# A change to a kernel

A Trainium2 kernel in Tile. Each change is traced through the code before it is run; then its result is given, and at the end why.

## The inputs

From the reference program:

~~~python
D_MODEL = 1024
BATCH = 1
SEQ = 128
DEPTH = 2
DEC_BATCH = 1
DEC_SEQ = 512
PAST_LEN = 128
GRID_W = 64
POS_BASE = 10000.0
EPS = 1e-6
N_MOD = 9
D_FF = 2816
N_HEADS_A = 16
HEAD_DIM_A = 64
D_INNER_A = N_HEADS_A * HEAD_DIM_A
N_GROUPS_A = 2
D_STATE = 128
CONV_A = 5
SSD_CHUNK = 128
D_XBC = D_INNER_A + 2 * N_GROUPS_A * D_STATE
POOL_WINDOWS = (2, 4, 8, 16)
N_POOL_GROUPS = len(POOL_WINDOWS)
POOL_GROUP_DIM = 128
D_POOL = N_POOL_GROUPS * POOL_GROUP_DIM
D_IN_EVEN = D_INNER_A + D_XBC + 2 * N_HEADS_A + D_POOL
D_OUT_EVEN = D_INNER_A + D_POOL
N_HEADS_C = 8
MLP_CHUNK = 128
D_C = 1024
HEAD_DIM_C = D_C // N_HEADS_C
D_D = 1024
CONV_D = 31
D_IN_ODD = 2 * D_C + 2 * D_D
D_OUT_ODD = D_C + D_D
N_EVEN = (DEPTH + 1) // 2
N_ODD = DEPTH // 2
kernel_name = 'hybrid_ssd_pool_gmlp_conformer_diffusion_step'
_first_inputs = setup_inputs
_narrow_inputs = setup_inputs
~~~

The reference program's inputs, by name, type and shape:

~~~text
x_prompt: float32 [1, 128, 1024]
x_sample: float32 [1, 512, 1024]
c: float32 [1, 1024]
state_ssd: float32 [1, 1, 2, 16, 64, 128]
c_ctx: float32 [1024]
w_mod: float32 [2, 1024, 9216]
b_mod: float32 [2, 9216]
norm_g: float32 [2, 3, 1024]
ffn_w_gate: float32 [2, 2, 1024, 2816]
ffn_w_up: float32 [2, 2, 1024, 2816]
ffn_w_down: float32 [2, 2, 2816, 1024]
ev_w_in: float32 [1, 1024, 3104]
ev_conv_w: float32 [1, 5, 1536]
ev_conv_b: float32 [1, 1536]
ev_dt_bias: float32 [1, 2, 16]
ev_a_log: float32 [1, 2, 16]
ev_d_skip: float32 [1, 16]
ev_ssd_norm_g: float32 [1, 1024]
ev_pool_w: float32 [1, 4, 128, 128]
ev_pool_scale: float32 [1, 512]
ev_w_out: float32 [1, 1536, 1024]
od_w_in: float32 [1, 1024, 4096]
od_v_ln_g: float32 [1, 1024]
od_v_ln_b: float32 [1, 1024]
od_sp_w: float32 [1, 8, 128, 128]
od_sp_b: float32 [1, 8, 128]
od_dw_w: float32 [1, 31, 1024]
od_dw_b: float32 [1, 1024]
od_cn_g: float32 [1, 1024]
od_cn_b: float32 [1, 1024]
od_w_out: float32 [1, 2048, 1024]
final_norm_g: float32 [1024]
~~~

## The kernel

This version passes the check below. Parts that the changes do not touch are left out, as marked.

~~~python
from contextlib import ExitStack
import numpy as np
import concourse.bass as bass
import concourse.bacc as bacc
import concourse.tile as tile
from concourse import mybir
from concourse.bass_utils import run_bass_kernel_spmd
F32 = mybir.dt.float32
F32R = mybir.dt.float32r
AF = mybir.ActivationFunctionType
ALU = mybir.AluOpType
PSUM = bass.MemoryType.PSUM
P = 128
D = 1024
KC = 8
T = 640
TH = 320
NP_TOK = 128
NCH = 5
DFF = 2816
NJ = 22
DEPTH = 2
# ... lines 23 to 28 stand in the diff
CONV_A = 5
CONV_D = 31
A, B = 0, 1
SL = (slice(0, TH), slice(TH, T))
SEGS = (((0, 128, 1), (128, 320, 0)), ((320, 640, 0),))
CV = {}
_o = 0
for _n, _w in (("b_mod", 2 * 72), ("norm_g", 2 * 3 * 8), ("final_g", 8), ("ev_cw", 5 * 12), ("ev_cb", 12),
               ("ssd_g", 8), ("pool_s", 4), ("dskip", 8), ("dw_w", 31 * 8), ("dw_b", 8), ("cn_g", 8),
               ("cn_b", 8), ("vln_g", 8), ("vln_b", 8)):
    CV[_n] = _o
    _o += _w
NCV = _o
def build(tc, ap):
    nc = tc.nc
# ... lines 44 to 56 stand in the diff
            return f"{p}_{uid[0]}"
# ... lines 58 to 70 stand in the diff
            return pspool.tile([P, cols], F32, tag="ps", name=nm("ps"))
        cv = cpool.tile([P, NCV], F32, name="cv")
        cst = cpool.tile([P, 3, P], F32, name="cst")
        ident, tri_le, tri_ge = cst[:, 0, :], cst[:, 1, :], cst[:, 2, :]
# ... lines 75 to 77 left out
        mod = cpool.tile([P, DEPTH, NMOD, KC, 2], F32, name="mod")
# ... lines 79 to 81 left out
        def cvc(name, i):
            o = CV[name] + i
            return cv[:, o:o + 1]
# ... lines 85 to 89 left out
        for L in range(DEPTH):
# ... lines 91 to 118 left out
                    add_unit(("ood", m), ap["woo"][m, :, 8 * P:16 * P], 8, 128)
            ffn_units(1)
        loaded = {}
        wpos = [0]
# ... lines 123 to 132 stand in the diff
        def prefetch(i):
            while wpos[0] < len(plan) and wpos[0] <= i:
                load_unit(plan[wpos[0]])
                wpos[0] += 1
        index = {k: i for i, k in enumerate(plan)}
        def W(key):
            prefetch(index[key] + LOOK)
            return loaded[key]
        mst = {}
        def open_mod():
            mst["ctx"] = ExitStack()
            mst["pool"] = mst["ctx"].enter_context(tc.tile_pool(name=nm("modw"), bufs=1, side="right",
                                                                reuse_waits="tile"))
            mst["crow"] = [mst["pool"].tile([P, D], F32, tag=f"crow{i}", name=nm("crow")) for i in range(2)]
            for i, t in enumerate(mst["crow"]):
                nc.scalar.dma_start(out=t, in_=ap["cc"][i].partition_broadcast(P))
# ... lines 149 to 158 stand in the diff
        items = mod_items()
        done = set()
        def mod_item(L, idx, c):
            w = mst["pool"].tile([P, D], F32, tag="wm", name=nm("wm"), bufs=2)
            nc.sync.dma_start(out=w, in_=ap["wm"][L, idx * KC + c])
            for cond in range(2):
                junk = mst["pool"].tile([P, D], mybir.dt.bfloat16, tag="junk", name=nm("junk"), bufs=1)
                V.tensor_tensor_reduce(out=junk, in0=w, in1=mst["crow"][cond], scale=1.0,
# ... lines 167 to 170 left out
                V.tensor_scalar(out=m, in0=m, scalar1=1.0, scalar2=cvc("norm_g", (L * 3 + idx // 3) * 8 + c),
                                op0=ALU.add, op1=ALU.mult)
# ... lines 173 to 184 left out
        def mcol(L, idx, c, cond):
            return mod[:, L, idx, c, cond:cond + 1]
        x = [slab() for _ in range(KC)]
        acc = [None, None]
        def stats(H, src):
            sq = tmp()
            S.activation(out=sq, in_=src, func=AF.Square)
            if acc[H] is None:
                acc[H] = sq
            else:
                V.tensor_add(acc[H], acc[H], sq)
        def finish(H):
            ps = psum()
            TE.matmul(ps[:, :TH], lhsT=ones_d, rhs=acc[H], start=True, stop=True)
            rs = tmp()
            S.activation(out=rs, in_=ps[:, :TH], func=AF.Sqrt, bias=eps_t)
            V.reciprocal(rs, rs)
            acc[H] = None
            return rs
# ... lines 204 to 220 stand in the diff
            TE.matmul(ps, lhsT=wl, rhs=xh, start=False, stop=stop)
        def run_units(H, keys, hnh, hnl, kouter=False, mid=None):
            pss = []
            ws = []
            for key in keys:
                ws.append(W(key))
                pss.append(psum())
            def one(i, k):
                wh, wl = ws[i]
                m = units[keys[i]][2]
                mm3(pss[i][:m, :TH], wh[:, k, :], wl[:, k, :], hnh[k][:, SL[H]], hnl[k][:, SL[H]], k == 0, k == 7)
            if kouter:
                for k in range(8):
                    for i in range(len(keys)):
                        one(i, k)
                    if mid and k in mid:
                        mid[k]()
            else:
                for i in range(len(keys)):
                    for k in range(8):
                        one(i, k)
            return pss
# ... lines 243 to 247 left out
        def out_task(H, m, key, sh, sl, L, gidx, last):
            wh, wl = W(key)
            n = len(sh)
            ps = psum()
            for k in range(n):
                mm3(ps[:, :TH], wh[:, k, :], wl[:, k, :], sh[k][:, SL[H]], sl[k][:, SL[H]], k == 0, k == n - 1)
            x_update(H, m, ps, L, gidx)
            if last:
                stats(H, x[m][:, SL[H]])
        def out_phase(keys, sh, sl, L, gidx, last, nxt=None, lag=3):
# ... lines 258 to 263 left out
            for i in range(8 + lag):
                if i < 8:
                    seq.append((A, i))
                if i >= lag:
                    seq.append((B, i - lag))
            ra = None
            for (H, m) in seq:
# ... lines 271 to 279 stand in the diff
            hnh = [None] * KC
# ... lines 281 to 296 stand in the diff
            hh, hl = {}, {}
            def post(H, j, pg, pu):
                if j not in hh:
                    hh[j] = slab(F32R, "p")
                    hl[j] = slab(F32R, "p")
                sg = tmp()
# ... lines 303 to 317 stand in the diff
                        pg, pu = run_units(H, keys[j], hnh, hnl)
                        post(H, j, pg, pu)
                    pump(3 if (L, f) == (0, 0) else 2)
                if gi < len(GROUPS) - 1:
                    need_mod(L, ig)
                    out_phase([("d", L, f, gi, m) for m in range(8)], [hh[j] for j in range(j0, j1)],
                              [hl[j] for j in range(j0, j1)], L, ig, False)
            def last(nxt):
                j0, j1 = GROUPS[-1]
                out_phase([("d", L, f, len(GROUPS) - 1, m) for m in range(8)], [hh[j] for j in range(j0, j1)],
                          [hl[j] for j in range(j0, j1)], L, ig, True, nxt)
            return last
        def c5(t):
            return t.rearrange("p (c t) -> p c t", t=P)
        def psum5():
            return ((psum(), 0, 3), (psum(), 3, 5))
        def ps5_at(ps, c, rows=slice(0, P)):
            t, c0, _ = ps[0] if c < 3 else ps[1]
            return t[rows, (c - c0) * P:(c - c0 + 1) * P]
        def even(prev):
            first = [("ei", "dt"), ("ei", 0), ("ei", 1), ("ei", 2)]
# ... lines 339 to 345 stand in the diff
            def pad_tile(n, zeros):
                t = ph.tile([P, n], F32, tag="s", name=nm("pad"))
                for a, b in zeros:
                    G.memset(t[:, a:b], 0.0)
                return t
            def fill(H, ps, pad, p0, s0):
                o = SL[H].start
                for (a, b, cond) in SEGS[H]:
# ... lines 354 to 356 left out
            bc = {}
            xs = {}
            z = {}
            def conv_post(H, u, ps):
                if H == A:
                    pads[u] = pad_tile(646, ((0, 2), (130, 132), (644, 646)))
                fill(H, ps, pads[u], 2, 132)
                if H == A:
                    return
                pad = pads.pop(u)
                ci = u + 8 if u < 4 else u - 4
                ac = ph.tile([P, 642], F32, tag="s", name=nm("cacc"))
                V.tensor_scalar(out=ac, in0=pad[:, 0:642], scalar1=cvc("ev_cw", ci), scalar2=cvc("ev_cb", ci),
                                op0=ALU.mult, op1=ALU.add)
                for i in range(1, CONV_A):
                    V.scalar_tensor_tensor(out=ac, in0=pad[:, i:i + 642], scalar=cvc("ev_cw", i * 12 + ci), in1=ac,
                                           op0=ALU.mult, op1=ALU.add)
                o = slab(F32, "p")
                S.activation(out=o[:, 0:128], in_=ac[:, 0:128], func=AF.Silu)
                S.activation(out=o[:, 128:640], in_=ac[:, 130:642], func=AF.Silu)
                if u < 4:
                    bc[u] = o
                else:
                    xs[u - 4] = o
            pooled = {}
            yph, ypl = {}, {}
            def pool_post(H, u, ps):
# ... lines 384 to 391 left out
                lo, hi = 0, 664
                sh = 1
                for step in range(g + 1):
                    nx = ph.tile([P, 664], F32, tag="s", name=nm("pl"))
                    if step == 0:
                        V.tensor_add(nx[:, 1:664], pad[:, 0:663], pad[:, 1:664])
                        lo, hi = 1, 664
                    else:
                        V.tensor_add(nx[:, lo + sh:hi - sh], cur[:, lo:hi - 2 * sh], cur[:, lo + 2 * sh:hi])
                        lo, hi = lo + sh, hi - sh
# ... lines 402 to 409 left out
            def pool_mm(g):
                yph[g] = slab(F32R)
                ypl[g] = slab(F32R)
                for H in (A, B):
                    ps = psum()
                    TE.matmul(ps[:, :TH], lhsT=poolw[:, g, :], rhs=pooled[g][:, SL[H]], start=True, stop=True)
                    t = tmp()
                    S.activation(out=t, in_=ps[:, :TH], func=AF.Copy, scale=cvc("pool_s", g))
                    split(t, yph[g][:, SL[H]], ypl[g][:, SL[H]])
            poolw = big("poolw", [P, 4, P])
            nc.scalar.dma_start(out=poolw, in_=ap["poolw"].rearrange("p (g d) -> p g d", d=P))
            hrow = big("hrow", [P, 2, 32])
            nc.scalar.dma_start(out=hrow, in_=ap["hrow"][0].partition_broadcast(P))
            sel0 = big("sel0", [64, 32])
            nc.scalar.dma_start(out=sel0, in_=ap["sel"])
            sel = big("sel", [64, 32], F32R)
            V.tensor_copy(sel, sel0)
# ... lines 427 to 433 stand in the diff
            wst = big("wst", [P, NCH, 32])
            rows = big("rows", [64, T], F32R)
            def dt_post(H, ps):
                S.copy(dtr[:, SL[H]], ps[:32, :TH])
            def dt_chain():
                ps = psum()
                pv = ps[:, :160].rearrange("p (c h) -> p c h", h=32)
# ... lines 441 to 447 stand in the diff
                V.scalar_tensor_tensor(out=e, in0=v, scalar=-1.0, in1=v, op0=ALU.mult, op1=ALU.max)
                S.activation(out=e, in_=e, func=AF.Exp, scale=-1.0)
                V.tensor_scalar(out=s, in0=e, scalar1=2.0, scalar2=None, op0=ALU.add)
                V.reciprocal(s, s)
                V.tensor_mul(s, s, e)
                V.tensor_mul(s2, s, s)
                V.tensor_scalar(out=q, in0=s2, scalar1=1.0 / 17.0, scalar2=None, op0=ALU.mult)
                for kk in range(7, 0, -1):
                    V.scalar_tensor_tensor(out=q, in0=q, scalar=1.0 / (2 * kk + 1), in1=s2, op0=ALU.add, op1=ALU.mult)
                V.scalar_tensor_tensor(out=q, in0=q, scalar=1.0, in1=s, op0=ALU.add, op1=ALU.mult)
                V.tensor_scalar(out=v, in0=v, scalar1=0.0, scalar2=None, op0=ALU.max)
# ... lines 459 to 465 stand in the diff
                G.memset(ab, 0.0)
                V.tensor_copy(af[:, :, 0:16], a[:, :, 0:16])
                V.tensor_copy(ab[:, :, 16:32], a[:, :, 16:32])
                pc = psum()
                pv = pc[:, :160].rearrange("p (c h) -> p c h", h=32)
                TE.matmul(pc[:, :160], lhsT=tri_le, rhs=af.rearrange("p c h -> p (c h)"), start=True, stop=False)
                TE.matmul(pc[:, :160], lhsT=tri_ge, rhs=ab.rearrange("p c h -> p (c h)"), start=False, stop=True)
                pt = psum()
# ... lines 474 to 485 left out
                for t, c0, c1 in pr:
                    n = (c1 - c0) * P
                    S.copy(rows[0:32, c0 * P:c1 * P], t[0:32, :n])
                    V.tensor_sub(rows[32:64, c0 * P:c1 * P], t[0:32, :n], rows[0:32, c0 * P:c1 * P])
            btok = {}
            sle, sge = {}, {}
            def b_chain(g):
# ... lines 493 to 499 stand in the diff
                ps = psum5()
# ... lines 501 to 507 stand in the diff
                        V.tensor_mul(c5(dst)[:, c0:c1, :], c5(t[:, :n * P]),
                                     tri[:, None, :].to_broadcast([P, n, P]))
            dt_post(A, pa[0])
            for i in range(3):
                conv_post(A, i, pa[1 + i])
            pb = run_units(B, first, hnh, hnl, kouter=True)
# ... lines 514 to 557 stand in the diff
                        TE.matmul(p[:, i * P:(i + 1) * P], lhsT=btok[g][:, c * P:(c + 1) * P],
                                  rhs=xw[:, c * P:(c + 1) * P], start=True, stop=True)
                    pst.append(p)
                fin = ph.tile([P, 2, P], F32, tag="fin", name=nm("fin"), bufs=1)
                for d in range(2):
                    S.copy(fin[:, d, :], pst[d][:, 0:P])
                nc.sync.dma_start(out=ap["ns"][:, :, j * P:(j + 1) * P].rearrange("d n q -> n d q"), in_=fin)
                for i in range(3):
                    for e in range(2):
# ... lines 567 to 637 stand in the diff
                out_phase([("eoa", m) for m in range(8)], yah, yal, 0, 5, True, nxt)
            return last
        def odd(prev):
            first = [("oga", 0), ("ogg", 0), ("oga", 1), ("ogg", 1)]
            hnh, hnl, pa = boundary(first, 1, 4, 3, prev)
# ... lines 643 to 645 left out
            ph = state["pool"]
            def big(name, shape, dt=F32):
                return ph.tile(shape, dt, tag=name, name=nm(name), bufs=1)
# ... lines 649 to 698 left out
            pb = run_units(B, first, hnh, hnl, kouter=True)
# ... lines 700 to 713 left out
            for q in range(2):
                pv = [psum() for _ in range(NCH)]
                for kp in range(4):
                    wh, wl = W(("ov", q, kp))
# ... lines 718 to 750 left out
            for j in range(8):
                us = []
                for H in (A, B):
                    pu, = run_units(H, [("ou", j)], hnh, hnl)
# ... lines 755 to 775 left out
            for H in (A, B):
# ... lines 777 to 785 left out
                rs = finish(H)
                for j in range(8):
                    t = tmp()
                    V.scalar_tensor_tensor(out=t, in0=co[j][:, SL[H]], scalar=cvc("cn_g", j), in1=rs,
                                           op0=ALU.mult, op1=ALU.mult)
                    S.activation(out=t, in_=t, func=AF.Silu, bias=cvc("cn_b", j))
                    split(t, ydh[j][:, SL[H]], ydl[j][:, SL[H]])
# ... lines 793 to 817 stand in the diff
        pv = odd(pv)
        pv = ffn(1, 1, pv)
        def final(H, rs):
            for c in range(KC):
                t = tmp()
                V.scalar_tensor_tensor(out=t, in0=x[c][:, SL[H]], scalar=cvc("final_g", c), in1=rs,
                                       op0=ALU.mult, op1=ALU.mult)
# ... lines 825 to 831 left out
def constants():
# ... lines 833 to 836 left out
    cst = np.concatenate([eye, le, ge], axis=1)
    sel = np.concatenate([np.eye(32, dtype=f), np.eye(32, dtype=f)], axis=0)
# ... lines 839 to 843 left out
    colp = np.concatenate([np.sin(ac), np.cos(ac)], axis=1).astype(f)
    posr = np.ascontiguousarray(rowp.T.reshape(4, P, 8).transpose(1, 0, 2).reshape(P, 32))
    posc = np.ascontiguousarray(colp.T.reshape(4, P, GRID_W).transpose(1, 0, 2).reshape(P, 4 * GRID_W))
    pinv = np.zeros((4, T), f)
    for gi, win in enumerate(POOL_WINDOWS):
        for o, n in ((0, NP_TOK), (NP_TOK, T - NP_TOK)):
            t = np.arange(n)
# ... lines 851 to 857 stand in the diff
    r = {}
    xt = np.concatenate([i["x_prompt"][0], i["x_sample"][0]], axis=0).T
    r["xT"] = c(xt.reshape(KC, P, T).transpose(1, 0, 2))
    for k, n in (("wg", "ffn_w_gate"), ("wu", "ffn_w_up")):
        r[k] = c(i[n].reshape(DEPTH, 2, KC, P, NJ, P).transpose(0, 1, 4, 3, 2, 5).reshape(DEPTH, 2, NJ, P, D))
    r["wd"] = c(i["ffn_w_down"].reshape(DEPTH, 2, NJ, P, KC, P).transpose(0, 1, 4, 3, 2, 5)
                .reshape(DEPTH, 2, KC, P, NJ * P))
# ... lines 865 to 869 left out
    r["wei"] = blocks(np.concatenate([bb, bx, zz, bp], axis=1))
    r["wdt"] = c(bd.reshape(KC, P, 32).transpose(1, 0, 2).reshape(P, 256))
    r["weo"] = blocks(i["ev_w_out"][0])
    w = i["od_w_in"][0]
    r["woi"] = blocks(np.concatenate([w[:, 0:1024], w[:, 2048:4096]], axis=1))
# ... lines 875 to 880 stand in the diff
        chunk_cols(i["ev_conv_w"][0]), chunk_cols(i["ev_conv_b"][0]), chunk_cols(i["ev_ssd_norm_g"][0]),
        chunk_cols(i["ev_pool_scale"][0]), chunk_cols(np.repeat(i["ev_d_skip"][0], 64)),
        chunk_cols(i["od_dw_w"][0]), chunk_cols(i["od_dw_b"][0]), chunk_cols(i["od_cn_g"][0]),
        chunk_cols(i["od_cn_b"][0]), chunk_cols(i["od_v_ln_g"][0]), chunk_cols(i["od_v_ln_b"][0])], axis=1))
    r["hrow"] = c(np.stack([i["ev_dt_bias"][0].reshape(32), i["ev_a_log"][0].reshape(32)], axis=0)[None])
    r["poolw"] = c(i["ev_pool_w"][0].transpose(1, 0, 2).reshape(P, 512))
    r["spw"] = c(i["od_sp_w"][0].transpose(2, 0, 1).reshape(P, 1024))
# ... lines 888 to 904 left out
~~~

## The check

Each version is built for the chip and then run in the instruction-level simulator with its race detector on. The run must end, and the outputs must be finite and agree with the reference within bounds. A version can fail by a data race, a semaphore race, a deadlock, NaN or inf, wrong values, a read of memory that it has not written, or a refusal by the build. The simulator fills memory that was never written with NaN and refuses most reads of bytes that still belong to an earlier tile. Tile gives a tile its slot at its first write; tiles of one tag take their slots in the order in which the code first writes them, while other ready work may be reordered; a deadlock over slots is found when the kernel is built.

## Change 1, to the kernel above

~~~diff
--- before.py
+++ after.py
@@ -23,6 +23,9 @@
 NMOD = 9
 NH = 16
 EPS = 1e-6
+WB = 11
+RB = 3
+PE_TAPS = 4
 GRID_W = 64
 GROUPS = ((0, 8), (8, 15), (15, 22))
 POOL_WINDOWS = (2, 4, 8, 16)
@@ -44,13 +47,13 @@
     V, S, TE, G = nc.vector, nc.scalar, nc.tensor, nc.gpsimd
     ctx = ExitStack()
     with ctx:
-        ctx.enter_context(tc.manual_schedule(engines={mybir.EngineType.PE, mybir.EngineType.SP}))
+        ctx.enter_context(tc.manual_schedule(engines={mybir.EngineType.PE}))
         cpool = ctx.enter_context(tc.tile_pool(name="consts", bufs=1))
         wpool = ctx.enter_context(tc.tile_pool(name="weights", bufs=1))
         spool = ctx.enter_context(tc.tile_pool(name="slabs", bufs=24))
         tpool = ctx.enter_context(tc.tile_pool(name="temps", bufs=8))
         pspool = ctx.enter_context(tc.tile_pool(name="psum", bufs=8, space=PSUM))
-        state = {"pool": None, "ctx": None}
+        state = {"pool": None, "ctx": None, "raw": None}
         uid = [0]
         def nm(p):
             uid[0] += 1
@@ -58,13 +61,15 @@
         def slab(dt=F32, where="s", cols=T):
             pool = spool if where == "s" else state["pool"]
             return pool.tile([P, cols], dt, tag="s", name=nm("slab"))
-        def open_phase(bufs):
+        def open_phase(bufs, raw=False):
             state["ctx"] = ExitStack()
             state["pool"] = state["ctx"].enter_context(tc.tile_pool(name=nm("phase"), bufs=bufs, reuse_waits="tile"))
+            state["raw"] = state["pool"] if raw else None
         def close_phase():
             if state["ctx"] is not None:
                 state["ctx"].close()
                 state["ctx"] = None
+                state["raw"] = None
         def tmp(cols=TH, dt=F32):
             return tpool.tile([P, cols], dt, tag="t", name=nm("tmp"))
         def psum(cols=512):
@@ -123,10 +128,11 @@
         LOOK = 2
         def load_unit(key):
             src, n, m = units[key]
-            raw = wpool.tile([P, n, m], F32, tag="w", name=nm("wr"), bufs=12)
+            rp, rtag, rb = (wpool, "w", WB) if state["raw"] is None else (state["raw"], "raw", RB)
+            raw = rp.tile([P, n, m], F32, tag=rtag, name=nm("wr"), bufs=rb)
             nc.sync.dma_start(out=raw, in_=src.rearrange("p (n m) -> p n m", m=m))
-            hi = wpool.tile([P, n, m], F32R, tag="w", name=nm("wh"), bufs=12)
-            lo = wpool.tile([P, n, m], F32R, tag="w", name=nm("wl"), bufs=12)
+            hi = wpool.tile([P, n, m], F32R, tag="w", name=nm("wh"), bufs=WB)
+            lo = wpool.tile([P, n, m], F32R, tag="w", name=nm("wl"), bufs=WB)
             S.copy(hi, raw)
             V.tensor_sub(lo, raw, hi)
             loaded[key] = (hi, lo)
@@ -149,10 +155,11 @@
                 S.activation(out=t, in_=t, func=AF.Silu)
         def close_mod():
             mst["ctx"].close()
-        open_mod()
         def mod_items():
             for L in range(DEPTH):
                 for idxs in ((0, 1), (2,), (3, 4), (5,), (6, 7), (8,)):
+                    if L == 0 and idxs == (0, 1):
+                        continue
                     for c in range(KC):
                         for idx in idxs:
                             yield L, idx, c
@@ -204,17 +211,16 @@
         def split(src, hi, lo):
             S.copy(hi, src)
             V.tensor_sub(lo, src, hi)
-        def apply_mod(H, rs, L, isc, ish, hnh, hnl):
-            for c in range(KC):
-                t = tmp()
-                o = SL[H].start
-                for (a, b, cond) in SEGS[H]:
-                    V.scalar_tensor_tensor(out=t[:, a - o:b - o], in0=x[c][:, a:b], scalar=mcol(L, isc, c, cond),
-                                           in1=rs[:, a - o:b - o], op0=ALU.mult, op1=ALU.mult)
-                    S.activation(out=hnh[c][:, a:b], in_=t[:, a - o:b - o], func=AF.Identity,
-                                 bias=mcol(L, ish, c, cond))
-                    V.scalar_tensor_tensor(out=hnl[c][:, a:b], in0=t[:, a - o:b - o], scalar=mcol(L, ish, c, cond),
-                                           in1=hnh[c][:, a:b], op0=ALU.add, op1=ALU.subtract)
+        def apply_mod(H, c, rs, L, isc, ish, hnh, hnl):
+            t = tmp()
+            o = SL[H].start
+            for (a, b, cond) in SEGS[H]:
+                V.scalar_tensor_tensor(out=t[:, a - o:b - o], in0=x[c][:, a:b], scalar=mcol(L, isc, c, cond),
+                                       in1=rs[:, a - o:b - o], op0=ALU.mult, op1=ALU.mult)
+                S.activation(out=hnh[c][:, a:b], in_=t[:, a - o:b - o], func=AF.Identity,
+                             bias=mcol(L, ish, c, cond))
+                V.scalar_tensor_tensor(out=hnl[c][:, a:b], in0=t[:, a - o:b - o], scalar=mcol(L, ish, c, cond),
+                                       in1=hnh[c][:, a:b], op0=ALU.add, op1=ALU.subtract)
         def mm3(ps, wh, wl, xh, xl, start, stop):
             TE.matmul(ps, lhsT=wh, rhs=xh, start=start, stop=False)
             TE.matmul(ps, lhsT=wh, rhs=xl, start=False, stop=False)
@@ -271,9 +277,8 @@
                 out_task(H, m, keys[m], sh, sl, L, gidx, True)
                 if H == B and m == 8 - lag:
                     ra = finish(A)
-                    if nxt:
-                        nxt(A, ra)
-            return ra
+            if nxt:
+                nxt(A, ra)
         def boundary(first_keys, L, isc, ish, prev):
             need_mod(L, isc)
             need_mod(L, ish)
@@ -281,16 +286,90 @@
             hnl = [None] * KC
             def nxt(H, rs):
                 if H == A:
+                    prefetch(index[first_keys[-1]])
                     for c in range(KC):
                         hnh[c] = slab(F32R)
                         hnl[c] = slab(F32R)
-                apply_mod(H, rs, L, isc, ish, hnh, hnl)
+                for c in range(KC):
+                    apply_mod(H, c, rs, L, isc, ish, hnh, hnl)
             prev(nxt)
             def mid():
                 nxt(B, finish(B))
             pa = run_units(A, first_keys, hnh, hnl, kouter=True, mid={1: mid})
             close_phase()
             return hnh, hnl, pa
+        def startup(keys):
+            sctx = ExitStack()
+            sp = sctx.enter_context(tc.tile_pool(name="startup", bufs=1, side="right"))
+            ccol = sp.tile([P, 2 * KC], F32, name="ccol")
+            nc.scalar.dma_start(out=ccol, in_=ap["ccol"])
+            posr = sp.tile([P, 4, 8], F32, name="posr")
+            posc = sp.tile([P, 4, 64], F32, name="posc")
+            nc.scalar.dma_start(out=posr, in_=ap["posr"].rearrange("p (c r) -> p c r", r=8))
+            nc.scalar.dma_start(out=posc, in_=ap["posc"].rearrange("p (c r) -> p c r", r=64))
+            nc.scalar.dma_start(out=cv, in_=ap["cvec"])
+            nc.scalar.dma_start(out=cst, in_=ap["cst"].rearrange("p (i t) -> p i t", t=P))
+            msel = sp.tile([P, 2], F32, name="msel")
+            nc.scalar.dma_start(out=msel, in_=ap["msel"])
+            for c in range(KC):
+                nc.sync.dma_start(out=x[c], in_=ap["xT"][:, c, :])
+            wms = []
+            for b in range(4):
+                w = sp.tile([P, KC, 512], F32, name=f"wm0_{b}")
+                nc.sync.dma_start(out=w, in_=ap["wm0"][b].rearrange("p (k m) -> p k m", m=512))
+                wms.append(w)
+                if b == 0:
+                    prefetch(len(keys) - 1)
+            scol = sp.tile([P, KC, 32], F32, name="scol")
+            G.memset(scol, 0.0)
+            S.activation(out=scol[:, :, 0:2], in_=ccol.rearrange("p (k c) -> p k c", c=2), func=AF.Silu)
+            for c in range(KC):
+                v = x[c][:, P:].rearrange("p (r w) -> p r w", w=GRID_W)
+                if c < 4:
+                    V.tensor_add(v, v, posr[:, c, :, None].to_broadcast([P, 8, GRID_W]))
+                else:
+                    V.tensor_add(v, v, posc[:, c - 4:c - 3, :].to_broadcast([P, 8, GRID_W]))
+                for H in (A, B):
+                    stats(H, x[c][:, SL[H]])
+            def block(b):
+                ps = psum()
+                for kk in range(2):
+                    for g in range(4):
+                        k = 4 * kk + g
+                        TE.matmul(ps[32 * g:32 * g + 32, :], lhsT=scol[:, k, :], rhs=wms[b][:, k, :],
+                                  start=(kk == 0), stop=(kk == 1))
+                r = sp.tile([P, 512], F32, tag="r", name=nm("r"), bufs=2)
+                S.copy(r, ps)
+                pt = psum()
+                for q in range(4):
+                    TE.matmul(pt[:, 2 * q:2 * q + 2], lhsT=r[:, q * P:(q + 1) * P], rhs=msel, start=True, stop=True)
+                for q in range(2):
+                    c = 2 * b + q
+                    V.tensor_scalar(out=mod[:, 0, 0, c, :], in0=pt[:, 2 * q:2 * q + 2], scalar1=cvc("b_mod", c),
+                                    scalar2=None, op0=ALU.add)
+                    m = mod[:, 0, 1, c, :]
+                    V.tensor_scalar(out=m, in0=pt[:, 4 + 2 * q:6 + 2 * q], scalar1=cvc("b_mod", KC + c), scalar2=1.0,
+                                    op0=ALU.add, op1=ALU.add)
+                    V.tensor_scalar(out=m, in0=m, scalar1=cvc("norm_g", c), scalar2=None, op0=ALU.mult)
+            rs = {}
+            rs[A] = finish(A)
+            rs[B] = finish(B)
+            hnh = [slab(F32R) for _ in range(KC)]
+            hnl = [slab(F32R) for _ in range(KC)]
+            ws = [W(k) for k in keys]
+            pss = {H: [psum() for _ in keys] for H in (A, B)}
+            for b in range(4):
+                block(b)
+                for c in (2 * b, 2 * b + 1):
+                    for H in (A, B):
+                        apply_mod(H, c, rs[H], 0, 1, 0, hnh, hnl)
+                for c in (2 * b, 2 * b + 1):
+                    for H in (A, B):
+                        for (wh, wl), ps in zip(ws, pss[H]):
+                            mm3(ps[:, :TH], wh[:, c, :], wl[:, c, :], hnh[c][:, SL[H]], hnl[c][:, SL[H]],
+                                c == 0, c == 7)
+            sctx.close()
+            return hnh, hnl, pss
         def ffn(L, f, prev):
             isc, ish, ig = (1, 0, 2) if f == 0 else (7, 6, 8)
             keys = [[("g", L, f, j), ("u", L, f, j)] for j in range(NJ)]
@@ -303,15 +382,25 @@
                 S.activation(out=sg, in_=pg[:, :TH], func=AF.Silu)
                 V.tensor_mul(sg, sg, pu[:, :TH])
                 split(sg, hh[j][:, SL[H]], hl[j][:, SL[H]])
-            hnh, hnl, pa = boundary(keys[0] + keys[1], L, isc, ish, prev)
-            open_phase(16)
-            if (L, f) == (0, 1):
+            if prev is None:
+                hnh, hnl, pss = startup(keys[0] + keys[1][:1])
+                open_phase(16, raw=True)
                 open_mod()
-            post(A, 0, pa[0], pa[1])
-            post(A, 1, pa[2], pa[3])
-            pb = run_units(B, keys[0] + keys[1], hnh, hnl, kouter=True)
-            post(B, 0, pb[0], pb[1])
-            post(B, 1, pb[2], pb[3])
+                for H in (A, B):
+                    post(H, 0, pss[H][0], pss[H][1])
+                for H in (A, B):
+                    pu, = run_units(H, keys[1][1:], hnh, hnl)
+                    post(H, 1, pss[H][2], pu)
+            else:
+                hnh, hnl, pa = boundary(keys[0] + keys[1], L, isc, ish, prev)
+                open_phase(16, raw=True)
+                if (L, f) == (0, 1):
+                    open_mod()
+                post(A, 0, pa[0], pa[1])
+                post(A, 1, pa[2], pa[3])
+                pb = run_units(B, keys[0] + keys[1], hnh, hnl, kouter=True)
+                post(B, 0, pb[0], pb[1])
+                post(B, 1, pb[2], pb[3])
             for gi, (j0, j1) in enumerate(GROUPS):
                 for j in range(max(j0, 2), j1):
                     for H in (A, B):
@@ -339,7 +428,7 @@
             hnh, hnl, pa = boundary(first, 0, 4, 3, prev)
             need_mod(0, 8)
             close_mod()
-            open_phase(25)
+            open_phase(29)
             ph = state["pool"]
             def big(name, shape, dt=F32):
                 return ph.tile(shape, dt, tag=name, name=nm(name), bufs=1)
@@ -427,7 +516,7 @@
             aneg = big("aneg", [P, 32])
             S.activation(out=aneg, in_=hrow[:, 1, :], func=AF.Exp)
             V.tensor_scalar(out=aneg, in0=aneg, scalar1=-1.0, scalar2=None, op0=ALU.mult)
-            dtr = big("dtr", [32, T])
+            dtr = ph.tile([32, T], F32, tag="s", name="dtr")
             dt = big("dt", [P, NCH, 32])
             nfb = big("nfb", [P, NCH, 32])
             dec = big("dec", [P, NCH, 32])
@@ -441,7 +530,7 @@
                 for c in range(NCH):
                     TE.matmul(pv[:, c, :], lhsT=dtr[:, c * P:(c + 1) * P], rhs=ident[:32, :32], start=True, stop=True)
                 def small():
-                    return ph.tile([P, NCH, 32], F32, tag="sm", name=nm("sm"), bufs=6)
+                    return tmp(NCH * 32).rearrange("p (c h) -> p c h", h=32)
                 v, e, s, s2, q = small(), small(), small(), small(), small()
                 bias = hrow[:, 0:1, :].to_broadcast([P, NCH, 32])
                 V.tensor_add(v, pv, bias)
@@ -459,7 +548,7 @@
                 V.scalar_tensor_tensor(out=dt, in0=q, scalar=2.0, in1=v, op0=ALU.mult, op1=ALU.add)
             def cum_chain():
                 def small():
-                    return ph.tile([P, NCH, 32], F32, tag="sm", name=nm("sm"), bufs=6)
+                    return tmp(NCH * 32).rearrange("p (c h) -> p c h", h=32)
                 a, af, ab = small(), small(), small()
                 V.tensor_mul(a, dt, aneg[:, None, :].to_broadcast([P, NCH, 32]))
                 G.memset(af, 0.0)
@@ -493,7 +582,7 @@
                 ps = psum5()
                 for c in range(NCH):
                     TE.matmul(ps5_at(ps, c), lhsT=bc[g][:, c * P:(c + 1) * P], rhs=ident, start=True, stop=True)
-                btok[g] = slab()
+                btok[g] = slab(F32, "p")
                 for t, c0, c1 in ps:
                     S.copy(btok[g][:, c0 * P:c1 * P], t[:, :(c1 - c0) * P])
             def score_chain(g):
@@ -501,7 +590,7 @@
                 for c in range(NCH):
                     TE.matmul(ps5_at(ps, c), lhsT=bc[g][:, c * P:(c + 1) * P], rhs=bc[2 + g][:, c * P:(c + 1) * P],
                               start=True, stop=True)
-                sle[g], sge[g] = slab(), slab()
+                sle[g], sge[g] = slab(F32, "p"), slab(F32, "p")
                 for t, c0, c1 in ps:
                     n = c1 - c0
                     for dst, tri in ((sle[g], tri_le), (sge[g], tri_ge)):
@@ -514,44 +603,50 @@
             dt_post(B, pb[0])
             for i in range(3):
                 conv_post(B, i, pb[1 + i])
-            side = {3: dt_chain, 5: cum_chain}
-            for u in range(3, 24):
+            eop = [("eop", m) for m in range(8)]
+            side = {3: dt_chain, 5: cum_chain, 7: lambda: b_chain(0), 9: lambda: score_chain(0)}
+            for u in range(3, 12):
                 for H in (A, B):
                     ps, = run_units(H, [("ei", u)], hnh, hnl)
-                    if u < 12:
-                        conv_post(H, u, ps)
-                    elif u >= 20:
-                        pool_post(H, u, ps)
-                    else:
-                        if H == A:
-                            z[u - 12] = slab(F32, "p")
-                        S.activation(out=z[u - 12][:, SL[H]], in_=ps[:, :TH], func=AF.Silu)
+                    conv_post(H, u, ps)
                 if u in side:
                     side[u]()
-            for g in range(4):
-                pool_mm(g)
-            b_chain(0)
-            score_chain(0)
-            eop = [("eop", m) for m in range(8)]
-            eop_tasks = [(H, m) for m in range(8) for H in (A, B)]
-            def pair(j):
+            def z_task(H, j):
+                def f():
+                    ps, = run_units(H, [("ei", 12 + j)], hnh, hnl)
+                    if H == A:
+                        z[j] = slab(F32, "p")
+                    S.activation(out=z[j][:, SL[H]], in_=ps[:, :TH], func=AF.Silu)
+                return f
+            def pool_task(H, g):
+                def f():
+                    ps, = run_units(H, [("ei", 20 + g)], hnh, hnl)
+                    pool_post(H, 20 + g, ps)
+                return f
+            fillers = [z_task(H, j) for j in range(8) for H in (A, B)]
+            fillers += [pool_task(H, g) for g in range(4) for H in (A, B)]
+            def fill_one():
+                if fillers:
+                    fillers.pop(0)()
+            xt, hf, hb, yps = {}, {}, {}, {}
+            def tr_part(j):
+                hf[j], hb[j] = slab(F32, "p"), slab(F32, "p")
+                nc.sync.dma_start(out=hf[j][:, P:2 * P], in_=ap["st"][0, :, j * P:(j + 1) * P])
+                nc.sync.dma_start(out=hb[j][:, 4 * P:5 * P], in_=ap["st"][1, :, j * P:(j + 1) * P])
+                ps = psum5()
+                for c in range(NCH):
+                    TE.matmul(ps5_at(ps, c), lhsT=xs[j][:, c * P:(c + 1) * P], rhs=ident, start=True, stop=True)
+                xt[j] = slab(F32, "p")
+                for t, c0, c1 in ps:
+                    S.copy(xt[j][:, c0 * P:c1 * P], t[:, :(c1 - c0) * P])
+            def st_part(j):
                 g = j // 4
-                hs = slice(2 * j, 2 * j + 2)
-                hf, hb = slab(), slab()
-                nc.sync.dma_start(out=hf[:, P:2 * P], in_=ap["st"][0, :, j * P:(j + 1) * P])
-                nc.sync.dma_start(out=hb[:, 4 * P:5 * P], in_=ap["st"][1, :, j * P:(j + 1) * P])
-                ps = psum5()
-                for c in range(NCH):
-                    TE.matmul(ps5_at(ps, c), lhsT=xs[j][:, c * P:(c + 1) * P], rhs=ident, start=True, stop=True)
-                xt = slab()
-                for t, c0, c1 in ps:
-                    S.copy(xt[:, c0 * P:c1 * P], t[:, :(c1 - c0) * P])
                 pst = []
                 for d, cs in ((0, (0, 1, 2, 3)), (1, (0, 2, 3, 4))):
-                    xw = slab()
+                    xw = slab(F32, "p")
                     w = wst[:, :, 16 * d + 2 * j:16 * d + 2 * j + 2]
                     V.tensor_mul(xw.rearrange("p (c h q) -> p c h q", c=NCH, h=2),
-                                 xt.rearrange("p (c h q) -> p c h q", c=NCH, h=2),
+                                 xt[j].rearrange("p (c h q) -> p c h q", c=NCH, h=2),
                                  w[:, :, :, None].to_broadcast([P, NCH, 2, 64]))
                     p = psum()
                     for i, c in enumerate(cs):
@@ -567,71 +662,98 @@
                         q = slice(e * 64, e * 64 + 64)
                         h = 2 * j + e
                         c = 1 + i
-                        V.scalar_tensor_tensor(out=c5(hf)[:, c + 1, q], in0=c5(hf)[:, c, q], scalar=dec[:, c, h:h + 1],
-                                               in1=c5(pst[0])[:, c, q], op0=ALU.mult, op1=ALU.add)
+                        V.scalar_tensor_tensor(out=c5(hf[j])[:, c + 1, q], in0=c5(hf[j])[:, c, q],
+                                               scalar=dec[:, c, h:h + 1], in1=c5(pst[0])[:, c, q],
+                                               op0=ALU.mult, op1=ALU.add)
                         c = 4 - i
-                        V.scalar_tensor_tensor(out=c5(hb)[:, c - 1, q], in0=c5(hb)[:, c, q],
+                        V.scalar_tensor_tensor(out=c5(hb[j])[:, c - 1, q], in0=c5(hb[j])[:, c, q],
                                                scalar=dec[:, c, 16 + h:17 + h], in1=c5(pst[1])[:, c - 1, q],
                                                op0=ALU.mult, op1=ALU.add)
-                yps = psum5()
-                for e in range(2):
-                    h = 2 * j + e
-                    q = slice(e * 64, e * 64 + 64)
-                    pf, pbk = psum5(), psum5()
-                    for pp, hh in ((pf, h), (pbk, 16 + h)):
-                        for t, c0, c1 in pp:
-                            TE.matmul(t[:, :(c1 - c0) * P], lhsT=sel[:, hh:hh + 1].to_broadcast([64, P]),
-                                      rhs=rows[:, c0 * P:c1 * P], start=True, stop=True)
-                    E = slab(F32, "p")
-                    for c in range(NCH):
-                        S.activation(out=c5(E)[:, c, :], in_=ps5_at(pf, c), func=AF.Identity, bias=nfb[:, c, h:h + 1])
-                    ctf, ctb = slab(F32, "p"), slab(F32, "p")
-                    for ct, pp in ((ctf, pf), (ctb, pbk)):
-                        S.activation(out=ct[:, P:3 * P], in_=pp[0][0][:, P:3 * P], func=AF.Exp)
-                        S.activation(out=ct[:, 3 * P:], in_=pp[1][0][:, :2 * P], func=AF.Exp)
-                        V.tensor_mul(ct[:, P:], ct[:, P:], bc[2 + g][:, P:])
-                    for c in range(NCH):
-                        V.scalar_tensor_tensor(out=c5(E)[:, c, :], in0=ps5_at(pbk, c), scalar=nfb[:, c, 16 + h:17 + h],
-                                               in1=c5(E)[:, c, :], op0=ALU.add, op1=ALU.min)
-                    S.activation(out=E, in_=E, func=AF.Exp)
-                    Gm = slab(F32, "p")
-                    for c in range(NCH):
-                        S.activation(out=c5(Gm)[:, c, :], in_=c5(sge[g])[:, c, :], func=AF.Copy,
-                                     scale=dt[:, c, 16 + h:17 + h])
-                    for c in range(NCH):
-                        V.scalar_tensor_tensor(out=c5(Gm)[:, c, :], in0=c5(sle[g])[:, c, :], scalar=dt[:, c, h:h + 1],
-                                               in1=c5(Gm)[:, c, :], op0=ALU.mult, op1=ALU.add)
-                    V.tensor_mul(Gm, Gm, E)
-                    for c in range(NCH):
-                        o = ps5_at(yps, c, q)
-                        TE.matmul(o, lhsT=c5(xt)[:, c, q], rhs=c5(Gm)[:, c, :], start=True, stop=(c == 0))
-                        if c > 0:
-                            TE.matmul(o, lhsT=c5(hf)[:, c, q], rhs=c5(ctf)[:, c, :], start=False, stop=False)
-                            TE.matmul(o, lhsT=c5(hb)[:, c, q], rhs=c5(ctb)[:, c, :], start=False, stop=True)
-                for t, c0, c1 in yps:
+            heads = {}
+            def head_part(h):
+                g = h // 8
+                pf, pbk = psum5(), psum5()
+                for pp, hh in ((pf, h), (pbk, 16 + h)):
+                    for t, c0, c1 in pp:
+                        TE.matmul(t[:, :(c1 - c0) * P], lhsT=sel[:, hh:hh + 1].to_broadcast([64, P]),
+                                  rhs=rows[:, c0 * P:c1 * P], start=True, stop=True)
+                E = slab(F32, "p")
+                for c in range(NCH):
+                    S.activation(out=c5(E)[:, c, :], in_=ps5_at(pf, c), func=AF.Identity, bias=nfb[:, c, h:h + 1])
+                ctf, ctb = slab(F32, "p"), slab(F32, "p")
+                for ct, pp in ((ctf, pf), (ctb, pbk)):
+                    S.activation(out=ct[:, P:3 * P], in_=pp[0][0][:, P:3 * P], func=AF.Exp)
+                    S.activation(out=ct[:, 3 * P:], in_=pp[1][0][:, :2 * P], func=AF.Exp)
+                for c in range(NCH):
+                    V.scalar_tensor_tensor(out=c5(E)[:, c, :], in0=ps5_at(pbk, c), scalar=nfb[:, c, 16 + h:17 + h],
+                                           in1=c5(E)[:, c, :], op0=ALU.add, op1=ALU.min)
+                S.activation(out=E, in_=E, func=AF.Exp)
+                for ct in (ctf, ctb):
+                    V.tensor_mul(ct[:, P:], ct[:, P:], bc[2 + g][:, P:])
+                Gm = slab(F32, "p")
+                for c in range(NCH):
+                    S.activation(out=c5(Gm)[:, c, :], in_=c5(sge[g])[:, c, :], func=AF.Copy,
+                                 scale=dt[:, c, 16 + h:17 + h])
+                for c in range(NCH):
+                    V.scalar_tensor_tensor(out=c5(Gm)[:, c, :], in0=c5(sle[g])[:, c, :], scalar=dt[:, c, h:h + 1],
+                                           in1=c5(Gm)[:, c, :], op0=ALU.mult, op1=ALU.add)
+                V.tensor_mul(Gm, Gm, E)
+                heads[h] = (Gm, ctf, ctb)
+            def y_part(j):
+                yp = psum5()
+                for c in range(NCH):
+                    for w in range(3 if c > 0 else 1):
+                        for e in range(2):
+                            q = slice(e * 64, e * 64 + 64)
+                            Gm, ctf, ctb = heads[2 * j + e]
+                            l, r = ((xt[j], Gm), (hf[j], ctf), (hb[j], ctb))[w]
+                            TE.matmul(ps5_at(yp, c, q), lhsT=c5(l)[:, c, q], rhs=c5(r)[:, c, :],
+                                      start=(w == 0), stop=(w == 2 or c == 0))
+                for t, c0, c1 in yp:
                     sl = slice(c0 * P, c1 * P)
                     V.scalar_tensor_tensor(out=xs[j][:, sl], in0=xs[j][:, sl], scalar=cvc("dskip", j),
                                            in1=t[:, :(c1 - c0) * P], op0=ALU.mult, op1=ALU.add)
                     V.tensor_mul(z[j][:, sl], z[j][:, sl], xs[j][:, sl])
                 for H in (A, B):
                     stats(H, z[j][:, SL[H]])
+            tr_part(0)
+            fill_one()
+            st_part(0)
+            head_part(0)
+            fill_one()
             for j in range(8):
-                if j == 4:
+                head_part(2 * j + 1)
+                if j == 2:
                     b_chain(1)
+                if j == 3:
                     score_chain(1)
-                pair(j)
-                for _ in range(4 if j < 4 else 0):
-                    H, m = eop_tasks.pop(0)
-                    out_task(H, m, eop[m], [yph[g] for g in range(4)], [ypl[g] for g in range(4)], 0, 5, False)
+                fill_one()
+                if j < 7:
+                    tr_part(j + 1)
+                fill_one()
+                if j < 7:
+                    st_part(j + 1)
+                    head_part(2 * j + 2)
+                y_part(j)
+            while len(fillers) > 2:
+                fill_one()
+            rs_y = [finish(A), finish(B)]
+            for g in range(3):
+                pool_mm(g)
+            while fillers:
+                fill_one()
+            pool_mm(3)
+            eop_tasks = [(H, m) for m in range(8) for H in (A, B)]
+            for H, m in eop_tasks:
+                out_task(H, m, eop[m], [yph[g] for g in range(4)], [ypl[g] for g in range(4)], 0, 5, False)
             yah, yal = [], []
             for j in range(8):
-                yah.append(slab(F32R))
-                yal.append(slab(F32R))
+                yah.append(slab(F32R, "p"))
+                yal.append(slab(F32R, "p"))
             for H in (A, B):
-                rs = finish(H)
                 for j in range(8):
                     t = tmp()
-                    V.scalar_tensor_tensor(out=t, in0=z[j][:, SL[H]], scalar=cvc("ssd_g", j), in1=rs,
+                    V.scalar_tensor_tensor(out=t, in0=z[j][:, SL[H]], scalar=cvc("ssd_g", j), in1=rs_y[H],
                                            op0=ALU.mult, op1=ALU.mult)
                     split(t, yah[j][:, SL[H]], yal[j][:, SL[H]])
             def last(nxt):
@@ -793,25 +915,7 @@
             def last(nxt):
                 out_phase([("ood", m) for m in range(8)], ydh, ydl, 1, 5, True, nxt)
             return last
-        nc.scalar.dma_start(out=cv, in_=ap["cvec"])
-        nc.scalar.dma_start(out=cst, in_=ap["cst"].rearrange("p (i t) -> p i t", t=P))
-        posr = tpool.tile([P, 4, 8], F32, tag="t", name="posr")
-        posc = tpool.tile([P, 4, 64], F32, tag="t", name="posc")
-        nc.scalar.dma_start(out=posr, in_=ap["posr"].rearrange("p (c r) -> p c r", r=8))
-        nc.scalar.dma_start(out=posc, in_=ap["posc"].rearrange("p (c r) -> p c r", r=64))
-        for c in range(KC):
-            nc.scalar.dma_start(out=x[c], in_=ap["xT"][:, c, :])
-        def start(nxt):
-            for c in range(KC):
-                v = x[c][:, P:].rearrange("p (r w) -> p r w", w=GRID_W)
-                if c < 4:
-                    V.tensor_add(v, v, posr[:, c, :, None].to_broadcast([P, 8, GRID_W]))
-                else:
-                    V.tensor_add(v, v, posc[:, c - 4:c - 3, :].to_broadcast([P, 8, GRID_W]))
-                for H in (A, B):
-                    stats(H, x[c][:, SL[H]])
-            nxt(A, finish(A))
-        pv = ffn(0, 0, start)
+        pv = ffn(0, 0, None)
         pv = even(pv)
         pv = ffn(0, 1, pv)
         pv = ffn(1, 0, pv)
@@ -851,7 +955,11 @@
             lo = np.clip(t - win // 2, 0, n)
             hi = np.clip(t - win // 2 + win, 0, n)
             pinv[gi, o:o + n] = f(1.0) / (hi - lo).astype(f)
-    return dict(cst=cst, sel=sel, posr=posr, posc=posc, pinv=pinv)
+    msel = np.zeros((P, 2), f)
+    for g in range(4):
+        msel[32 * g, 0] = 1.0
+        msel[32 * g + 1, 1] = 1.0
+    return dict(cst=cst, sel=sel, msel=msel, posr=posr, posc=posc, pinv=pinv)
 def layout(i):
     i = {k: np.asarray(v) for k, v in i.items()}
     c = np.ascontiguousarray
@@ -875,6 +983,8 @@
     r["wov"] = c(w[:, 1024:2048].reshape(4, 2, P, 2, 512).transpose(3, 0, 2, 1, 4).reshape(2, 4, P, 1024))
     r["woo"] = blocks(i["od_w_out"][0])
     r["wm"] = c(i["w_mod"].transpose(0, 2, 1).reshape(DEPTH, 72, P, D))
+    r["wm0"] = c(i["w_mod"][0, :, 0:2048].reshape(KC, P, 2, 4, 256).transpose(3, 1, 0, 2, 4).reshape(4, P, KC * 512))
+    r["ccol"] = c(np.stack([i["c"][0], i["c_ctx"]], axis=1).reshape(KC, P, 2).transpose(1, 0, 2).reshape(P, 2 * KC))
     r["cc"] = c(np.stack([i["c"][0], i["c_ctx"]], axis=0))
     r["cvec"] = c(np.concatenate([
         chunk_cols(i["b_mod"]), chunk_cols(i["norm_g"]), chunk_cols(i["final_norm_g"]),
~~~

### Trace

1. Hunks in order.
   - Constants: `WB = 11`, `RB = 3`; SP leaves `manual_schedule`, PE stays.
   - `load_unit`: tag "w" goes from 12 to 11 slots; in `raw` phases the raw tile moves to the phase's "raw" tag.
   - `open_mod()` at the top goes; `mod_items` skips layer 0, idx 0 and 1.
   - `apply_mod` is per chunk; `nxt` moves to the end of `out_phase`.
   - `startup` is new: right-side pool, `wm0` blocks, `scol`, `msel`, six accumulators.
   - `ffn` branches on `prev is None`.
   - `even`: phase tag "s" goes from 25 to 29 slots; `dtr`, `btok`, `sle`, `sge`, `xt`, `hf`, `hb`, `xw` and `yah`/`yal` use it; `small()` uses temps.
   - Work per pair is split into `tr_part`, `st_part`, `head_part`, `y_part` with fillers; the old start-up block goes; host arrays are added.

2. Does `startup` compute the same modulation? `wm0` is laid out as block, partition, k, then idx times 256. With b=1, q=0 the chunk is 2, shift comes from `pt[:, 0:2]` and scale from `pt[:, 4:6]`; the biases are `cvc("b_mod", c)` and `cvc("b_mod", KC + c)`. Rows 32g and 32g+1 of `r` hold the two conditions, and `msel` sums the four quadrants. `G.memset(scol, 0.0)` precedes the Silu into columns 0:2, so all 128 rows of `ps` are written and finite. The Trainium skill's PSUM page says that `first_mm` clears only the quadrants written, so four groups open in different quadrants of one bank are independent. The values close.

3. PSUM and weights in `startup`. `pss` holds six banks and `ps`, `pt` the other two, which makes eight; `S.copy(r, ps)` and the two `V.tensor_scalar` reads free the pair. Tag "w": three units keep 6 tiles; unit 3 peaks at 9 and settles at 8; unit 4 takes 9, 10, 11. Eleven slots are just enough.

4. Space in `startup`: slabs 61440, weights 45056, temps 10240, `wms` 65536, `scol` 1024, `r` 4096, plus about 7 KiB of small tiles: about 190 KiB, below 208. In `even`, the widest "s" tile is 664*4 = 2656 bytes: 25 slots, `dtr` 2560 and "sm" 3840 gave 72800 bytes; 29 slots give 77024. That is +4224, against -4096 from `WB`: +128 net. Visible: 61440 + 45056 + 10240 + 77024 = 193760; `cv`, `cst`, `mod` 5008; printed `big` tiles and `fin` about 8.8 KB: about 207600 of about 212,800. The remaining constants and tiles stand in left-out lines, so this total cannot be finished; the growth is 128 bytes.

5. Now the 29 slots of "s" in `even`. Which tiles live when the pair loop starts? `bc` has 4, `xs` 8, `btok[0]` 1, `sle[0]` and `sge[0]` 2. `bc[0]` is last read by `score_chain(0)` at u=9, because `head_part` reads `bc[2 + g]`; so `bc` counts 3. `dtr` ends with `dt_chain`, pads and `ac` with their units. Base: 3 + 8 + 3 = 14.

6. Trip j=0. `tr_part(0)` adds `hf`, `hb`, `xt` (17); the first filler makes `z[0]` (18); `st_part(0)` passes `xw` through; heads 0 and 1 each keep `Gm`, `ctf`, `ctb` (24). The filler makes `z[1]` (25) and `tr_part(1)` adds 3 (28). `st_part(1)` needs one slot at a time for `xw`: 29 fits, since the matmuls on the first `xw` free it for the second. `head_part(2)` then takes `E` and lacks a slot for `ctf`.

7. Is that a deadlock? PE is held in code order, but the PE work of `head_part(2)` is only `sel` by `rows` into four banks and needs no "s" slot. `y_part(0)` needs two more banks, six of eight in all, and reads only heads 0 and 1. It runs; `hf[0]`, `hb[0]`, `xt[0]`, six head tiles and `xs[0]` come free; `ctf` gets its slot. ACT and DVE are not in the manual list. Trip 0 passes.

8. Trip j=1 has one `xs` fewer and one `z` more: 3 + 7 + 3 + 3 + 6 + 6 = 28 before `xw` of `st_part(2)`. It fits again.

9. Trip j=2. `head_part(5)` completes heads 4 and 5. Then `if j == 2: b_chain(1)` runs `btok[g] = slab(F32, "p")`, one extra tile. The filler makes `z[3]`; `tr_part(3)` makes its three. The list, before `st_part(3)`:
   - `bc[1]`, `bc[2]`, `bc[3]`: 3 (`bc[1]` is read by `score_chain(1)` in trip 3).
   - `xs[2..7]`: 6, each read last in its `y_part`.
   - `z[0..3]`: 4, read by the final normalisation.
   - `btok[0]`, `btok[1]`: 2; `btok[0]` is read by `st_part(3)` itself (3 // 4 = 0).
   - `sle[0]`, `sge[0]`: 2, read by heads 6 and 7.
   - `Gm`, `ctf`, `ctb` of heads 4 and 5: 6, read by `y_part(2)`.
   - `hf`, `hb`, `xt` of pairs 2 and 3: 6.
   Sum 29, which is `open_phase(29)`.

10. `st_part(3)` begins with `xw = slab(F32, "p")`, first written by `V.tensor_mul(xw...)`: a thirtieth tile. Who can free one? Heads 4 and 5, pair 2's three and `xs[2]` go only after `y_part(2)`. Its matmuls stand after those of `st_part(3)`, `rhs=xw[:, c * P:(c + 1) * P]`, in PE's fixed order. `bc[1]`, `sle[0]` and `sge[0]` need PE work of trip 2's end or trip 3. `btok[0]` needs the very matmul that waits for `xw`. So `xw` waits for `y_part(2)` and `y_part(2)` waits, in PE order, for `xw`. DVE and ACT freedom does not help, unlike in step 7, since the blocked item here feeds PE matmuls that stand before `y_part(2)`.

11. Could the count be one too high? `y_part(1)` freed pair 1's tiles, heads 2 and 3 and `xs[1]`, all already left out. `z[0]` and `z[1]` stay for `in0=z[j][:, SL[H]]` at the end. All 29 are first written before `xw` in code order. Any "s" tile in left-out lines would only add to it.

12. Later places, briefly. `pool_mm(0..2)` comes while `hnh`/`hnl` fill the slab pool: six temps plus `rs_y`'s two are all eight, so it closes only if `pool_post`, partly left out, takes no temp. `yah`/`yal` 16 plus `z` 8 is 24 of 29. `pinv` handling is left out.

13. Weighing: the start-up path closes on banks, weight slots and values. The fault of steps 9 and 10 is fixed by slot counts and PE's manual order, so it holds on every schedule and would be met at the build. Forecast: a slot deadlock in tag "s" of the `even` phase at `st_part(3)`.

Verdict before the run: it deadlocks (chance of passing: 8 in 100).

### Result

The version deadlocked.

~~~text
DeadlockException: Deadlock detected!
Tile slab_993_6740 (needed by I-6741, InstTensorTensor from kernel.py::648) is waiting for a slot of tag 's' of pool 'phase_759' (bufs=29); all of that tag's slots are held by slab_780_5287, slab_782_5297, slab_790_5369, slab_827_5648, slab_835_5720, slab_838_5730, slab_846_5802, slab_854_5874, slab_857_5884, slab_858_5885, slab_866_5959, slab_874_6031, slab_884_6079, slab_911_6248, slab_947_6467, slab_948_6469, slab_949_6470, slab_952_6480, slab_964_6553, slab_965_6554, slab_966_6567, slab_976_6631, slab_977_6632, slab_978_6645, slab_981_6664, slab_986_6698, slab_987_6700, slab_988_6701, slab [cut]
Tile wh_1131_7566 (needed by I-7568, InstTensorCopy from kernel.py::136) is waiting for a slot of tag 'w' of pool 'weights' (bufs=11); all of that tag's slots are held by wh_1023_6903, wh_1059_7124, wh_1095_7345, wh_944_6438, wh_983_6669, wl_1024_6904, wl_1060_7125, wl_1096_7346, wl_945_6439, wl_984_6670, wr_1130_7564.
If the tiles on a line above must be live at the same time, raise bufs= for their tag or give some of them another tag.
  line 1008, in kernel: with tile.TileContext(nc) as tc:
~~~

## Trying a fix

Steps 9 and 10 found this: I-6741 at `kernel.py::648` is `st_part(3)` writing `xw`, with all 29 slots of `phase_759` held (list cut). The `weights` line follows from PE's block. One fewer live tile is needed: `btok[1]`, first read by `st_part(4)`, can wait until trip 3.

~~~diff
--- before.py
+++ after.py
@@ -724,7 +724,6 @@
             for j in range(8):
                 head_part(2 * j + 1)
-                if j == 2:
+                if j == 3:
                     b_chain(1)
-                if j == 3:
                     score_chain(1)
                 fill_one()
~~~

Trip 2 holds 28 tiles before `xw`, as trips 0 and 1 do, so `st_part(3)` fits in 29. Trip 3 peaks below that: `btok[0]` is finished, and `bc[1]`, `bc[2]`, `sle[0]` and `sge[0]` go before `st_part(4)`, leaving 26 plus `xw`. No space is added. The risk is a hidden fault later: six temps of `pool_mm` wait for slabs beside `rs_y`, though PE can still finish the last filler. Chance of passing: 82 in 100.

The patched version passed the check.

The patch cures the fault: trip 2 needs one slot fewer, the build finishes and the check passes, though no chip ran it. It gives up only the overlap of `b_chain(1)` with trip 2. "Trip 3 peaks below that" holds only up to `xw`: after it, `E`, `ctf` and `ctb` of head 8 bring 26 to 29, and `Gm` waits for `y_part(3)`.

## Why change 1 failed

A full tag is safe only while something that can run without the waiting tile frees a slot; `manual_schedule` fixes PE's order, so an earlier matmul must not need a release by a later one. Before the change `pair(j)` finished its output matmuls before `pair(j + 1)` began, its `xw`, `xt`, `hf`, `hb` and `btok` came from the slab pool, and `b_chain(1)` waited until j == 4.

On a chip. The build stops while the instructions are being ordered, so no program exists and nothing reaches a chip.

The trace in hindsight. The forecast before the first run was right. Steps 9 and 10 decided it, and they hold: the slots are full at the first `xw` of `st_part(3)`, whose matmuls stand before `y_part(2)` on PE.

The recounts of steps 6 and 8 (28 before `xw`) hold too. Step 4's space sum rested on left-out lines. The patched version leaves them unchanged and passes, so that doubt is settled. Step 12 is too strict where it says that the place "closes only if" `pool_post` takes no temp. The matmuls of the last two fillers need PSUM banks and weights but no temp, and once they have run `hnh` and `hnl` come free. Then `yph` and `ypl` get their slabs and `split` frees the temps, so a temp in `pool_post` would wait but not deadlock.

To carry over. When work is split into parts and interleaved under a fixed PE order, count the live tiles of the shared tag at each first write, trip by trip, and check that some work frees a slot without standing, in PE's order, after a matmul that needs the waiting tile; one early `b_chain(1)` is enough to tip a full tag.
